# A change to a kernel

A Trainium2 kernel in raw Bass. Each change is traced through the code before it is run; then its result is given, and at the end why.

## The inputs

From the reference program:

~~~python
D_MODEL = 1024
BATCH = 1
SEQ = 512
DEPTH = 1
LRU_WIDTH = 1024
LRU_BLOCKS = 16
LRU_BLOCK_W = LRU_WIDTH // LRU_BLOCKS
CONV_WIDTH = 4
LRU_C = 8.0
HEAD_DIM = 64
N_Q_HEADS = 16
N_KV_HEADS = 4
Q_PER_KV = N_Q_HEADS // N_KV_HEADS
ATTN_WIDTH = N_Q_HEADS * HEAD_DIM
KV_WIDTH = N_KV_HEADS * HEAD_DIM
WINDOW = 128
BLOCK = 128
ROPE_THETA = 10000.0
D_FF = 2816
MACARON_SCALE = 0.5
NORM_EPS = 1e-6
MASK_VALUE = -1e30
IN_WIDTH = 2 * LRU_WIDTH + ATTN_WIDTH + 2 * KV_WIDTH + 2 * D_MODEL
IN_SPLITS = (
    LRU_WIDTH,
    2 * LRU_WIDTH,
    2 * LRU_WIDTH + ATTN_WIDTH,
    2 * LRU_WIDTH + ATTN_WIDTH + KV_WIDTH,
    2 * LRU_WIDTH + ATTN_WIDTH + 2 * KV_WIDTH,
    2 * LRU_WIDTH + ATTN_WIDTH + 2 * KV_WIDTH + D_MODEL,
)
DEPTH_2 = 2
GRID_W = 64
CTX_LEN = 256
N_EVEN = (DEPTH_2 + 1) // 2
N_ODD = DEPTH_2 // 2
EPS = 1e-6
FOURIER_GROUPS = 4
FOURIER_GROUP_DIM = 128
FOURIER_WIDTH = FOURIER_GROUPS * FOURIER_GROUP_DIM
CONV_GROUPS = 4
CONV_WIDTH_2 = 512
CONV_K = 3
def setup_inputs(seed=0):
    out = dict(first_inputs(seed))
    for name, value in second_inputs(seed + 1).items():
        if name != "x":
            out[name + "_2"] = value
    return out
def setup_inputs(seed=0):
    import zlib
    import numpy as np
    out = dict(_drawn_inputs(seed))
    spreads = {}
    factors = {'lru_b_a': 8.0,
     'lru_b_x': 8.0,
     'attn_sinks': 4.373,
     'ffn2_post_g': 2.977,
     'ctx_2': 4.66,
     'b_mod_2': 4.467,
     'norm_mix_g_2': 6.726,
     'norm_ffn_g_2': 35.295,
     'q_norm_g_2': 64.0,
     'k_norm_g_2': 64.0,
     'sink_logit_2': 8.0,
     'b_router_g_2': 64.0,
     'b_router_e_2': 64.0}
    for name, (base, spread) in spreads.items():
        noise = np.random.default_rng([zlib.crc32(name.encode()), seed]).standard_normal(out[name].shape)
        drawn = base * np.exp(spread * noise) if base else spread * noise
        out[name] = __import__('jax').numpy.asarray(drawn.astype(out[name].dtype))
    for name, factor in factors.items():
        out[name] = (out[name] * factor).astype(out[name].dtype)
    return out
~~~

## The kernel

This version passes the check below. Parts that the changes do not touch are left out, as marked.

~~~python
from contextlib import ExitStack
import numpy as np
import concourse.bass as bass
from concourse import mybir
F32 = mybir.dt.float32
F32R = mybir.dt.float32r
I32 = mybir.dt.int32
U32 = mybir.dt.uint32
ACT = mybir.ActivationFunctionType
ALU = mybir.AluOpType
AX = mybir.AxisListType
P = 128
D = 1024
KT = D // P
S = 512
C = 256
SC = S + C
# ... lines 18 to 23 left out
NE = 32
NG = 4
EF = 512
MB = 64
NBMAX = -(-2 * SC // MB) + NE
TABW = NBMAX + 1
# ... lines 30 to 37 left out
XBR, QT, KV, VT, GA, GATE, GL, PL, PA, OUT1 = 0, 8, 16, 18, 20, 28, 36, 44, 52, 60
# ... lines 39 to 61 left out
    rounds, loads, plan, at = 1, 0, {}, {"w": 0, "d": 0}
# ... lines 63 to 72 left out
CONSTS = [("ident", 128), ("ones", 128), ("swap1", 128), ("swap2", 128), ("headsum", 128), ("before", 128),
          ("mask1", 256), ("mask2", 384), ("eps", 1), ("half", 1), ("gdesc", NG), ("edesc", NE), ("head", 4 * P), ("of_head", 32), ("tri_lt", NE), ("tri_le", NE), ("count", max(TABW, MB)), ("spread", MB), ("tok", 2 * TT), ("thr", 16)]
DFT = [("cs_d", 2 * P), ("c_ctx", 2 * C), ("s_ctx", 2 * C), ("c_lat", 4 * S), ("s_lat", 4 * S)]
def offsets(fields):
    at, out = 0, {}
# ... lines 78 to 84 left out
def program(nc, d):
    ctx = ExitStack()
    with ctx:
        def sb(name, shape, dt=F32):
            return ctx.enter_context(nc.sbuf_tensor(name, shape, dt))
        def sem(name):
            return ctx.enter_context(nc.semaphore(name))
# ... lines 92 to 102 left out
        w_low = [sb(f"w_low{s}", [P, SLOT], F32R) for s in range(2)]
        u_split = sb("u_split", [P, KT * SC], F32R)
        u_high = u_split[:, 0:KT * S].rearrange("p (k t) -> p k t", k=KT)
        u_low = sb("u_low", [P, KT, S], F32R)
        w_high = sb("w_high", [P, 2, PIECE], F32R)
        act_high = sb("act_high", [P, FT, S], F32R)
        act_low = sb("act_low", [P, FT, S], F32R)
        sb("big_rest", [P, BIG - 2 * FT * S])
        tabs_split = sb("tabs_split", [P, 4, S], F32R)
        cxt = cxt_s[:, :].rearrange("p (k t) -> p k t", k=KT)
        lat = sb("lat", [P, KT, S])
        vecs = sb("vecs", [P, VEC_N])
        consts = sb("consts", [P, CONST_N])
        mod = sb("mod", [P, 2, 6, KT, 2])
        amod = sb("amod", [P, 2, 2, 2, KT])
        half_g = sb("half_g", [P, 2, KT])
        lam8 = sb("lam8", [P, 8, KT])
        small = sb("small", [P, 96])
        rs = sb("rs", [P, SC])
        tmp = sb("tmp", [P, 4, S])
# ... lines 123 to 184 left out
        ac = part(24 * SC, [TT, 2 * P])
        u2_low = u_split[:, :].rearrange("p (k t) -> p k t", k=KT)
        y_at = 16 * SC - FT * S
        y_low = flat[1][:, y_at:y_at + KT * SC].rearrange("p (k t) -> p k t", k=KT)
        u2_high = y_low
        y_high = flat[0][:, 0:KT * SC].rearrange("p (k t) -> p k t", k=KT)
        ring_at = 24 * SC - FT * S, FT * S - PIECE
        assert TT * 2 * P >= PIECE and 24 * SC + TT * 2 * P + DFT_AT["c_lat"][0] <= FT * S + ring_at[1]
        even_ring = [flat[1][:, a:a + PIECE] for a in ring_at]
        ffn_ring = [w_high[:, h, :] for h in range(2)]
        dft = part(24 * SC + TT * 2 * P, [DFT_AT["c_lat"][0]])
        csd = dft[:, 0:2 * P]
        c_ctx = dft[:, 2 * P:2 * P + 2 * C].rearrange("p (l t) -> p l t", l=2)
        s_ctx = dft[:, 2 * P + 2 * C:2 * P + 4 * C].rearrange("p (l t) -> p l t", l=2)
        c_lat = ar_f[:, 0:4 * S].rearrange("p (l t) -> p l t", l=4)
        s_lat = tmp[:, :, :]
        sq_out = part(m0_at + 2 * D, [KT, S])
        assert att2 <= FT * S and KT * SC <= ring_at[0]
        h_high, h_low = flat[1][:, 0:KT * SC].rearrange("p (k t) -> p k t", k=KT), u2_low
        wslot = [part(2048 * c, [2048]) for c in range(6)]
        wside = [v[:, 0:2048] for v in slot] + [ar_f[:, c * 2048:(c + 1) * 2048] for c in range(2)] + \
            [v[:, :, :].rearrange("p a t -> p (a t)") for v in (tabs, tmp)]
        m0 = 6 * 2048
        xg = part(m0, [D])
        xT = part(m0 + D, [KT, MB])
        hsil = part(m0 + D + EF, [EF])
        hmul = part(m0 + 2 * D, [EF])
        hT = part(m0 + 2 * D + EF, [EF // P, MB])
        ysb = part(m0 + 2 * D + EF + 256, [D])
        scal = part(m0 + 3 * D + 256 + EF, [12, TT])
        third_at = m0 + 3 * D + 256 + EF + 12 * TT
        wthird = [ar_u[:, c * 2048:(c + 1) * 2048] for c in (0, 2, 1)] + [part(third_at + c * 2048, [2048]) for c in range(3)]
        wsets = [wslot, wside, wthird]
        rotated = 10
        assert m0 == m0_at
        yrows = [[part((2 * t + x) * D, [D]) for x in range(2)] for t in range(TT)]
        row_bufs = [xg] + [part(third_at + n * D, [D]) for n in range(2)] + [part(m0 + D, [D])]
        rt = third_at + 2 * D
        lg = part(rt, [TT, ROUTE])
        lgT = part(m0 + D, [SC])
        ge = part(rt + 216, [TT, NG])
        gsel = part(rt + 240, [TT, NG])
        ecand = part(rt + 264, [TT, NE])
        elog = part(rt + 456, [TT, NE])
        oh = [part(rt + 648 + 192 * n, [TT, NE]) for n in range(2)]
        choices = part(rt + 648, [2, TT, NE])
        both = part(rt + 1032, [TT, NE])
        picked = part(rt + 1032, [2, TT, NE])
        rank = part(rt + 1224, [TT, NE])
        over = part(rt + 1416, [TT, NE])
        wr = part(rt + 1608, [KT, ROUTE])
        nbb = part(rt + 1968, [P])
        cmpb = part(rt + 2096, [TABW + 1])
        col = part(rt + 2096 + TABW + 1, [8])
        pos_f = part(rt + 2200, [2, 2, TT])
        place = part(rt + 2200 + 4 * TT, [2, TT])
        at_place = part(m0 + D, [2 * TT, P])
        in_block = part(m0 + D + 2 * TT * P, [2 * TT, TABW])
        used, tab_f = (part(rt + 2200 + 6 * TT + TABW * n, [TABW]) for n in range(2))
        tab_u = sb("tab_u", [P, TABW], U32)
        out_u = sb("out_u", [P, TABW], U32)
        idx_u = sb("idx_u", [P, 1], U32)
        put_u = sb("put_u", [P, 1], U32)
        exp_i = sb("exp_i", [1, TABW + 2], I32)
        two_banks = [ctx.enter_context(nc.psum_tensor(f"bank{2 * i}_{2 * i + 1}", [P, 1024], F32)) for i in range(2)]
        bank = [two_banks[i // 2][:, (i % 2) * 512:(i % 2 + 1) * 512] for i in range(4)]
        bank += [ctx.enter_context(nc.psum_tensor(f"bank{i}", [P, 512], F32)) for i in range(4, 8)]
        loaded, vecs_loaded, x_loaded = sem("loaded"), sem("vecs_loaded"), [sem(f"x_loaded{n}") for n in range(4)]
        small_loaded, dft_loaded = sem("small_loaded"), sem("dft_loaded")
        wload = [sem(f"wload{s}") for s in range(2)]
        full = [sem(f"full{j}") for j in range(4)]
        free = [sem(f"free{j}") for j in range(4)]
        phase_done = sem("phase_done")
        mod_load = [sem(f"mod_load{h}") for h in range(2)]
        mod_done, crow_loaded, crow_ready, tabs_loaded = (sem(n) for n in ("mod_done", "crow_loaded", "crow_ready", "tabs_loaded"))
        an_ready, lat_ready, vh_ready, v_ready = (sem(n) for n in ("an_ready", "lat_ready", "vh_ready", "v_ready"))
        sqk_ready, pair_ready, pair_summed = (sem(n) for n in ("sqk_ready", "pair_ready", "pair_summed"))
        sqd_ready, acc_ready = (sem(n) for n in ("sqd_ready", "acc_ready"))
        silu_ready, scaled_ready = sem("silu_ready"), sem("scaled_ready")
        sq_ready, ssum_ready, std_ready, u_ready = (sem(n) for n in ("sq_ready", "ssum_ready", "std_ready", "u_ready"))
        cond_ready, cxt_loaded, csq_ready = sem("cond_ready"), sem("cxt_loaded"), sem("csq_ready")
        wh_ready, wh_used, wl_ready = sem("wh_ready"), sem("wh_used"), sem("wl_ready")
        mh_ready, mu_ready, mx_ready = (sem(n) for n in ("mh_ready", "mu_ready", "mx_ready"))
        un_ready, ah_ready, act_ready = (sem(n) for n in ("un_ready", "ah_ready", "act_ready"))
        xc_ready, roped = sem("xc_ready"), sem("roped")
        lin_full, lin_free = sem("lin_full"), sem("lin_free")
        gx_ready, decay_ready, msq_ready, mult_ready = (sem(n) for n in ("gx_ready", "decay_ready", "msq_ready", "mult_ready"))
        rcol_full, rcol_ready = sem("rcol_full"), sem("rcol_ready")
        gate_ready = sem("gate_ready")
        rope_full, rope_free = sem("rope_full"), sem("rope_free")
        qsq_ready, qsum_full, qstd_ready, qn_ready = (sem(n) for n in ("qsq_ready", "qsum_full", "qstd_ready", "qn_ready"))
        qrec_ready, qspread_full = sem("qrec_ready"), sem("qspread_full")
        s_full, s_evac, max_ready = (sem(n) for n in ("s_full", "s_evac", "max_ready"))
        exp_ready, t_full, t_evac = (sem(n) for n in ("exp_ready", "t_full", "t_evac"))
        rec_ready, rec_full, rec_copied, o_full, o_evac = (sem(n) for n in ("rec_ready", "rec_full", "rec_copied", "o_full", "o_evac"))
        ac_full, ac_ready, dft_full = (sem(n) for n in ("ac_full", "ac_ready", "dft_full"))
        mrg_ready = sem("mrg_ready")
        routing = {n: sem(n) for n in ("lg_full", "lg_copied", "exps_in", "exps", "routed", "route_sums", "expert", "table",
                                       "xt_tr", "xt_cp", "xt_out", "y_last", "got0", "got1", "sum_ready", "sum_tr", "sum_read")}
        moe = [routing | {n: sem(f"{n}_{l}") for n in
                          ("gathered", "xt_full", "xt_ready", "gate_full",
                           "up_full", "sg_ready", "h_ready", "htp_full", "ht_ready", "y_ready", "y_written",
                           "w2_done")} for l in range(2)]
        mload = [[sem(f"mload{g}_{l}") for g in range(3)] for l in range(2)]
# ... lines 289 to 295 stand in the diff
        def loads(l, b, g):
            if b % 3 == 0:
                return mload[l][g], 32 * (b // 3 + 2)
            if b % 3 == 1:
                return sload[l][g], 32 * (b // 3 + 2)
            return tload[g], 32 * ((rotated // 3) * l + b // 3 + 1)
        ROUTED = "onehot", "nblk", "cmp"
        ROUTE_SUMS = "logits", "counts", "ranks", "starts", "exp_row", "tab_full"
        def routed(l, step):
            return (len(ROUTED) + 2 * TT) * l + ROUTED.index(step) + 1
        def placed(l, n):
            return (len(ROUTED) + 2 * TT) * l + len(ROUTED) + n
        def route_sum(l, step):
            return len(ROUTE_SUMS) * l + ROUTE_SUMS.index(step) + 1
        EARLY_ROWS = 4
        class Phase:
            def __init__(self, eng):
                self.eng, self.n = eng, 0
            def end(self):
                self.n += 1
                self.eng.drain().then_inc(phase_done, 1)
                self.eng.wait_ge(phase_done, 4 * self.n)
        UNITS = 4 * KT
        Y_ORDER = [0, 4, 5, 1, 6, 7, 2, 3]
        R_EO, L_EO, W_EO = plan["even_out"][0], plan["even_out"][1], PIECES_BEFORE["even_out"]
        HALVES = [slice(h * PIECE, (h + 1) * PIECE) for h in range(2)]
        def in_ring(p):
            return flat[0][:, FT * S - (4 - p) * PIECE:FT * S - (3 - p) * PIECE] if p in (2, 3) else even_ring[p % 2]
        R_EI, L_EI, W_EI = plan["even_in"][0], plan["even_in"][1], PIECES_BEFORE["even_in"]
        STREAMS = (0, 0, S), (1, S, C)
        def out_ring(p):
            return hx[:, 0:PIECE] if p == 0 else even_ring[p % 2]
        def unit(second, U):
            n, kv, i = U // 8, U // 4 % 2, U % 4
            lo, hi = max(n - 1, 0), (min(n + 1, LT - 1) if second else n) + 1
            return 4 * kv + i, n, kv, lo, hi, (lo - n + 1) * P, hi - lo + (2 if second else 0)
        def turned(second, U, g=0):
            return (UNITS if second else 0) + sum(-(-2 * unit(second, u)[6] // 4) for u in range(U)) + g
        HEAD_TILES = [kt2[:, x, a:b] for x in range(2) for a, b in ((0, S), (S, SC))] + [qt2[:, x, :] for x in range(KT)]
        ROTATED = [0, 2] + list(range(4, 4 + KT))
        NORMS = f[0:8, 4:7, :]
        R_QKV, L_QKV, W_QKV = plan["qkv"][0], plan["qkv"][1], PIECES_BEFORE["qkv"]
        SQ_DONE = 2 * KT
        def width(T):
            return HEAD_TILES[T].shape[1]
        def qkv_ring(p):
            return flat[1][:, KT * SC + p % 4 * PIECE:KT * SC + (p % 4 + 1) * PIECE]
        def ffn_piece(q):
            if q < 4 * GU_ROUNDS:
                j = q % 4
                return j // 2, slice((j % 2) * PIECE, (j % 2 + 1) * PIECE), q % 4
            T, p = divmod(q - 4 * GU_ROUNDS, DOWN_PIECES)
            return T % 2, slice(p * PIECE, min((p + 1) * PIECE, SLOT)), q % 4
        def ring_of(p):
            return p if p < 4 else p % 2
        def piece_at(p):
            return p % 4 // 2, slice((p % 2) * PIECE, (p % 2 + 1) * PIECE)
        R_MIX, W_MIX = plan["mixer"][0], PIECES_BEFORE["mixer"]
        ATT_STEPS = 3 * (UNITS + 3)
        R_WO, L_WO, W_WO = plan["wo"][0], plan["wo"][1], PIECES_BEFORE["wo"]
# ... lines 356 to 366 left out
        def _(sp):
# ... lines 368 to 373 left out
            def stream(name, its, first=0):
                r0, l0, c0 = plan[name]
                with sp.Fori(first, its) as i:
                    for s in range(2):
                        sp.wait_ge(full[2 * s + 1], r0 + i)
                        sp.dma_start(slot[s][:, 0:CHUNK],
                                     d["w"][bass.ds(c0 + 2 * i + s, 1)].rearrange("a p n -> (a p) n")).then_inc(wload[s], 16)
            def stream_down(name):
                r0, l0, c0 = plan[name]
                with sp.Fori(0, 2) as i:
                    for t in range(4):
# ... lines 385 to 389 left out
                        sp.dma_start(slot[s][:, :],
                                     d["wd"][bass.ds(c0 + 4 * i + t, 1)].rearrange("a p n -> (a p) n")).then_inc(wload[s], 16)
            def stream_paired(name, its):
                r0, l0, c0 = plan[name]
                with sp.Fori(0, its) as i:
                    for s in range(2):
# ... lines 396 to 398 left out
                        sp.dma_start(slot[s][:, 0:CHUNK],
                                     d["w"][bass.ds(c0 + 2 * i + s, 1)].rearrange("a p n -> (a p) n")).then_inc(wload[s], 16)
            def stream_experts(l):
# ... lines 402 to 406 left out
                def load(c, e, n=0, wanted=None):
                    dst = wsets[n][c].rearrange("p (k f) -> p k f", k=4 if c < 4 else 2)
                    src = (w1, w3, w2)[c // 2][bass.ds(e + l * NE, 1), c % 2].rearrange("e p k f -> (e p) k f")
                    sp.dma_start(dst, src, cond=wanted).then_inc((mload[l], sload[l], tload)[n][GROUP[c]], 16)
                def block_of(b, done, n=0):
                    e = sp.value_load(exp_i[0:1, bass.ds(b, 1)], min_val=0, max_val=NE - 1)
# ... lines 413 to 438 left out
                last = sp.value_load(exp_i[0:1, TABW:TABW + 1], min_val=15, max_val=NBMAX - 1)
                pairs = sp.value_load(exp_i[0:1, TABW + 1:TABW + 2], min_val=2, max_val=NBMAX // 2 - rotated // 2)
# ... lines 441 to 458 left out
                for b in range(3, rotated):
                    block_of(b, b - 2, b % 3)
                block_of(rotated, rotated - 2, 1)
                block_of(rotated + 1, rotated, 0)
                with sp.Fori(1, pairs) as i:
                    block_of(2 * i + rotated, 2 * i + rotated - 1, 1)
                    block_of(2 * i + rotated + 1, 2 * i + rotated, 0)
                with sp.Fori(2 * pairs + rotated, last + 1) as b:
                    block_of(b, b, 1)
                sp.wait_ge(q["gate_full"], last + 1)
# ... lines 469 to 482 left out
            for t in range(LT):
                sp.wait_ge(moe[1]["sum_read"], TT + t + 1)
                sp.dma_start(d["out"][:, :, t * P:(t + 1) * P], lat[:, :, t * P:(t + 1) * P]).then_inc(stored, 16)
            sp.wait_ge(stored, 16 * LT)
        @block.tensor
        def _(pe):
            phase = Phase(pe)
            norms = [0]
            def split_products(out, piece, low, high, ready, first, last, free_piece=True, low_ready=None):
                n = len(high)
                for k in range(n):
                    if ready:
                        ready(k)
# ... lines 496 to 501 left out
                for k in range(n):
                    mm = nc.tensor.matmul(out, piece[1][k], high[k], start=False, stop=(last and k == n - 1))
# ... lines 504 to 512 left out
            def opening(J, r0, w0, piece):
# ... lines 514 to 518 left out
                for k in range(KT):
                    pe.wait_ge(v_ready, KT * J + k + 1)
                    last = k == KT - 1
                    for j in range(3):
# ... lines 523 to 525 left out
                        if last:
                            mm.then_inc(wh_used, 1)
                        if j < 2:
                            mm = nc.tensor.matmul(bank[j][:, :], wl[k], uh[k], start=False, stop=last)
                            if last:
# ... lines 531 to 539 left out
            def gate_up(n, J):
# ... lines 541 to 552 left out
                with pe.Fori(1, GU_ROUNDS) as i:
                    for j in range(4):
                        tile(j, w0 + j + 1 + i * 4, r0 + i)
            def split_round(name, i, w0, parts, ready, rings=ffn_ring, js=range(4)):
                r0, _, _ = plan[name]
                for j in js:
# ... lines 559 to 562 left out
                    split_products(bank[j][:, :], piece, *parts[j], ready[j], True, True).then_inc(full[j], 1)
            def split_dense(name, its, w0, parts, ready, rings=ffn_ring):
                with pe.Fori(0, its) as i:
                    split_round(name, i, w0, parts, ready, rings)
            def down(n):
                r0, _, _ = plan[f"down{n}"]
                w0 = PIECES_BEFORE[n]
                with pe.Fori(0, 2) as i:
# ... lines 571 to 589 left out
            def both_opening(w0, r0, ring, high, low0):
# ... lines 591 to 593 left out
                for k in range(KT):
                    pe.wait_ge(mu_ready, low0 + k + 1)
                    at, first, last = slice(k * P, (k + 1) * P), k == 0, k == KT - 1
                    for h in range(2):
# ... lines 598 to 600 left out
                        if last:
                            mm.then_inc(wh_used, 1)
                        for st, a, n in STREAMS:
                            mm = nc.tensor.matmul(bank[2 * h + st][:, 0:n], w_low[0][:, HALVES[h]][:, at], high[:, k, a:a + n],
                                                  start=False, stop=last)
                            if last:
# ... lines 607 to 692 left out
            def moe_layer(l):
# ... lines 694 to 705 left out
                def rows(t):
# ... lines 707 to 711 left out
                for t in range(EARLY_ROWS):
                    rows(t)
# ... lines 714 to 718 left out
                nc.tensor.matmul(bank[3][:, 0:nt * NE], const("before"), flat_both, start=True, stop=False)
# ... lines 720 to 727 left out
                for t in range(EARLY_ROWS, nt):
                    rows(t)
# ... lines 730 to 736 left out
                lo, hi = slice(0, MB), slice(MB, 2 * MB)
                def spread_x(b, part, fetched):
                    pe.wait_ge(q["gathered"], 16 * fetched)
                    nc.tensor.matmul(bank[2][:, 0:MB], xg[part, 0:D:KT], ident[part, part], start=True, stop=True)
                    for k in range(1, KT):
                        tr = nc.tensor.transpose(bank[2][:, k * MB:(k + 1) * MB], xg[part, k:D:KT], ident[part, part])
# ... lines 743 to 763 left out
                def out(b, held, first=False):
                    w, landed = held
                    pe.wait_ge(q["ht_ready"], b + 1)
                    if not first:
                        pe.wait_ge(q["y_ready"], b)
# ... lines 769 to 776 left out
                def spread_h(b):
                    pe.wait_ge(q["h_ready"], b + 1)
                    nc.tensor.matmul(bank[6][:, 0:MB], hmul[hi, 0:EF:EF // P], ident[hi, hi], start=True, stop=True)
                    for k in range(1, EF // P):
                        tr = nc.tensor.transpose(bank[6][:, k * MB:(k + 1) * MB], hmul[hi, k:EF:EF // P], ident[hi, hi])
                    tr.then_inc(q["htp_full"], 1)
                pe.wait_ge(q["expert"], l + 1)
                last = pe.value_load(exp_i[0:1, TABW:TABW + 1], min_val=15, max_val=NBMAX - 1)
                pairs = pe.value_load(exp_i[0:1, TABW + 1:TABW + 2], min_val=2, max_val=NBMAX // 2 - rotated // 2)
# ... lines 786 to 791 left out
                for b in range(rotated):
                    block(b, rotating(b), (hi, lo)[b % 2], (b + 1) // 2 + 1, b == 0)
                with pe.Fori(0, pairs) as i:
                    block(2 * i + rotated, in_side(i + 5), hi, i + rotated // 2 + 1)
                    block(2 * i + rotated + 1, in_main(i + 6), lo, i + rotated // 2 + 2)
                with pe.Fori(pairs + rotated // 2, last + 1 - pairs - rotated // 2) as n:
                    block(n + pairs + rotated // 2, in_side(n), lo, n + 2)
# ... lines 799 to 850 left out
            def mixer_tile(t, lo, hi, ready=None):
# ... lines 852 to 855 left out
                for n in range(2 * KT):
# ... lines 857 to 859 left out
                    if ready and n % 2 == 0:
                        ready(n // 2)
# ... lines 862 to 931 left out
            with pe.Fori(1, 4) as i:
# ... lines 933 to 1098 left out
        def _(act):
            phase = Phase(act)
            norms = [0]
            def squares(src, u, a=0, last=True, after=None):
                for k in range(KT):
# ... lines 1104 to 1106 left out
                    if last:
# ... lines 1108 to 1118 left out
            def junction(J, g, high_of, ready, from_x=False):
                for k in range(KT):
# ... lines 1121 to 1124 left out
                    nc.scalar.activation(high_of(k), lat[:, k, :], ACT.Copy, scale=g[:, k:k + 1]).then_inc(ready, 1)
# ... lines 1126 to 1235 left out
                nc.scalar.activation(u_high[:, x:x + 4, at], f[:, x:x + 4, at], ACT.Copy).then_inc(mh_ready, 1)
            def att_rows(second, G):
                N = (UNITS // 4 if second else 0) + G
                act.wait_ge(rec_full, 2 * N + 1)
                nc.scalar.activation(rec_rows, bank[7][0:8, 0:P], ACT.Copy).then_inc(rec_copied, 1)
            def att_spread(second, G):
                N = (UNITS // 4 if second else 0) + G
                act.wait_ge(rec_full, 2 * N + 2)
                if N:
                    act.wait_ge(o_evac, N)
                nc.scalar.activation((rec2 if second else rec1).rearrange("p i q -> p (i q)"), bank[7][:, :], ACT.Copy).then_inc(rec_copied, 1)
            def moe_layer(l):
                q, nt = moe[l], TILES_OF[l]
                act.dma_start(wr, d["wr"][l]).then_inc(small_loaded, 16)
                shifts(l, 1, 8 + 2 * l, nt == TT)
                act.wait_ge(q["lg_full"], l + 1)
                i = nc.scalar.activation(lgT[0:ROUTE, 0:S], bank[2][0:ROUTE, :], ACT.Copy)
                if nt == TT:
                    i = nc.scalar.activation(lgT[0:ROUTE, S:SC], bank[3][0:ROUTE, 0:C], ACT.Copy)
                i.then_inc(q["lg_copied"], 1)
                act.wait_ge(q["exps_in"], 2 * l + 1)
                nc.scalar.activation(ge[:, 0:nt, :], ge[:, 0:nt, :], ACT.Exp).then_inc(q["exps"], 1)
                def rows(t):
                    row = row_bufs[t % len(row_bufs)]
                    act.wait_ge(q["xt_tr"], TT * l + t + 1)
                    if t > 0 and t % len(row_bufs) == 0:
                        act.wait_ge(q["xt_out"], 16 * (TT * l + t))
                    nc.scalar.activation(row[:, 0:512], bank[0][:, :], ACT.Copy)
                    nc.scalar.activation(row[:, 512:D], bank[1][:, :], ACT.Copy).then_inc(q["xt_cp"], 1)
                    act.wait_ge(q["xt_cp"], TT * l + t + 1)
                    act.dma_start(d["rows"][l][t * P:(t + 1) * P, :], row).then_inc(q["xt_out"], 16)
                for t in range(EARLY_ROWS):
                    rows(t)
                act.wait_ge(q["exps_in"], 2 * l + 2)
                nc.scalar.activation(scal[:, 5, 0:nt], scal[:, 4, 0:nt], ACT.Exp).then_inc(q["exps"], 1)
                for t in range(EARLY_ROWS, nt):
                    rows(t)
                def silu(b, first=False):
                    act.wait_ge(q["gate_full"], b + 1)
                    if not first:
                        act.wait_ge(q["h_ready"], b)
                    nc.scalar.activation(hsil[MB:2 * MB, :], bank[0][0:MB, :], ACT.Silu).then_inc(q["sg_ready"], 1)
                def copy_y(b, rows, written=None):
                    act.wait_ge(q["w2_done"], b + 1)
                    if written is not None:
                        act.wait_ge(q["y_written"], 16 * written)
                    nc.scalar.activation(ysb[rows, 0:EF], bank[4][0:MB, :], ACT.Copy)
                    nc.scalar.activation(ysb[rows, EF:D], bank[4][MB:2 * MB, :], ACT.Copy).then_inc(q["y_ready"], 1)
                lo, hi = slice(0, MB), slice(MB, 2 * MB)
                act.wait_ge(q["expert"], l + 1)
                last = act.value_load(exp_i[0:1, TABW:TABW + 1], min_val=15, max_val=NBMAX - 1)
                pairs = act.value_load(exp_i[0:1, TABW + 1:TABW + 2], min_val=2, max_val=NBMAX // 2 - rotated // 2)
                for b in range(rotated):
                    silu(b, b == 0)
                    copy_y(b, (lo, hi)[b % 2], b // 2 if b > 0 and b % 2 == 0 else None)
                with act.Fori(0, pairs) as i:
                    silu(2 * i + rotated)
                    copy_y(2 * i + rotated, lo, i + rotated // 2)
                    silu(2 * i + rotated + 1)
                    copy_y(2 * i + rotated + 1, hi)
# ... lines 1296 to 1302 stand in the diff
                        act.wait_ge(q[f"got{t % 2}"], 32 * ((TT * l + t) // 2))
                    for x in range(2):
                        rows_of = d["yb"][l][x * SC + t * P:x * SC + t * P + P, :]
                        act.dma_start(yrows[t][x], rows_of).then_inc(q[f"got{t % 2}"], 16)
                if l == 0:
                    for p in range(4):
                        qkv_high(p)
                    for t in range(nt):
                        act.wait_ge(q["sum_read"], t + 1)
                        src = lat[:, :, t * P:(t + 1) * P] if t < LT else cxt[:, :, (t - LT) * P:(t - LT + 1) * P]
                        nc.scalar.activation(u2[:, :, t * P:(t + 1) * P], src, ACT.Square).then_inc(sq_ready, 1)
                phase.end()
            halves = [slice(h * PIECE, (h + 1) * PIECE) for h in range(2)]
            def mixer_high(p):
                s, at = piece_at(p)
                used = p - 3 if p < 6 else p - 1
                high(s, at, ring_of(p), 16 * (plan["mixer"][1] + p // 4 + 1), W_MIX + used, hi_ring, lows=True)
            def mixer_first():
                for p in range(2):
                    mixer_high(p)
            act.wait_ge(vecs_loaded, 16)
            ffn(1, 0, "ffn1_pre_g", 0, mixer_first)
            act.wait_ge(mod_done, len(MOD_OF[1]))
            act.dma_start(tabs[:, 0:2, :], d["rope"][:, 0:2, :]).then_inc(tabs_loaded, 16)
            for p in (2, 3):
                mixer_high(p)
            junction(1, vec("mix_pre_g"), lambda k: u_high[:, k, :], vh_ready)
            std()
            ba, bx = vec("lru_b_a"), vec("lru_b_x")
            def raw(x):
                act.wait_ge(full[x % 4], done(QT + x))
                nc.scalar.activation(qk1[:, x, :], bank[x % 4][:, :], ACT.Copy).then_inc(free[x % 4], 1)
            def values(t):
                if t == VT:
                    act.wait_ge(rcol_ready, 1)
                act.wait_ge(full[t % 4], done(t))
                for at in range(2):
                    n = 2 * (t - VT) + at
                    x = nc.scalar.activation(v1[:, n, :], bank[t % 4][:, at * C:(at + 1) * C], ACT.Copy, scale=rs_col[:, n:n + 1])
                x.then_inc(free[t % 4], 1)
            def lru_gates(t):
                act.wait_ge(lin_full, t + 1)
                if t > 3:
                    act.wait_ge(gx_ready, t - 3)
                nc.scalar.activation(gr[:, t, :], bank[4][:, :], ACT.Sigmoid, bias=ba[:, t:t + 1])
                nc.scalar.activation(gi[:, t % 4, :], bank[5][:, :], ACT.Sigmoid, bias=bx[:, t:t + 1]).then_inc(lin_free, 1)
            def decays(first, last):
                for t in range(first, last):
                    nc.scalar.activation(xbr[:, t, 0:S], gr[:, t, :], ACT.Exp, scale=lam8[:, 1, t:t + 1])
                act.drain()
                for t in range(first, last):
                    if t > 3:
                        act.wait_ge(msq_ready, t - 3)
                    nc.scalar.activation(gr[:, t, :], gr[:, t, :], ACT.Tanh, scale=lam8[:, 0, t:t + 1])
                    nc.scalar.activation(tmp[:, t % 4, :], xbr[:, t, 0:S], ACT.Square).then_inc(decay_ready, 1)
            def roots():
                for t in range(KT):
                    act.wait_ge(msq_ready, t + 1)
                    nc.scalar.activation(gr[:, t, :], gr[:, t, :], ACT.Sqrt).then_inc(mult_ready, 1)
            def tanh_half(t, v):
# ... lines 1363 to 1452 left out
            squares(cxt[:, :, :], u2, S, last=False)
# ... lines 1454 to 1466 left out
            def even_chunk(c, i=0, more=True):
                s = c % 2
                for h in range(2):
# ... lines 1470 to 1472 left out
                    for st, a, n in STREAMS:
                        j = 2 * h + st
                        act.wait_ge(full[j], R_EI + 1 + c + i * 2)
                        nc.scalar.activation(pt[:, bass.ds(4 * i + 2 * c + h, 1), a:a + n].rearrange("p a t -> p (a t)"), bank[j][:, 0:n],
# ... lines 1477 to 1479 left out
            with act.Fori(1, 3) as i:
# ... lines 1481 to 1586 left out
        def _(dve):
# ... lines 1588 to 1807 left out
            def moe_layer(l):
# ... lines 1809 to 1867 left out
                nthr = -(-2 * SC // 2 // MB)
# ... lines 1869 to 1881 left out
                nc.vector.tensor_scalar(ovi, ovi, MB.bit_length() - 1, None, ALU.logical_shift_right)
# ... lines 1883 to 1891 left out
                nc.vector.scalar_tensor_tensor(elv, start, float(MB), rkv, ALU.mult, ALU.add)
# ... lines 1893 to 1901 left out
                nc.vector.scalar_tensor_tensor(place[:, :, 0:nt], blk, -float(MB), row, ALU.mult, ALU.add)
# ... lines 1903 to 1906 left out
                for t in range(nt):
                    for x in range(2):
                        nc.vector.tensor_scalar(in_block[:, 2 * t + x, :], const("count")[:, 0:TABW], pos_f[:, 1, x, t:t + 1],
                                                const("tok")[:, x * TT + t:x * TT + t + 1], ALU.is_equal, ALU.mult)
                        nc.vector.tensor_scalar(at_place[:, 2 * t + x, :].rearrange("p (n r) -> p n r", n=2),
                                                const("spread").unsqueeze(1).to_broadcast([P, 2, MB]), place[:, x, t:t + 1], None,
# ... lines 1913 to 1916 left out
                nc.vector.tensor_scalar(exp_i[0:1, TABW + 1:TABW + 2], bank[7][0:1, TABW:TABW + 1], -1.0 - rotated, None, ALU.add)
# ... lines 1918 to 1926 left out
                nc.vector.tensor_tensor(tab_u[0:MB, :], used[0:MB, :], tab_f[0:MB, :], ALU.add)
                nc.vector.tensor_tensor(tab_u[MB:P, 0:TABW - 1], used[MB:P, 1:TABW], tab_f[MB:P, 1:TABW], ALU.add)
                nc.vector.tensor_scalar(out_u[0:MB, :], used[0:MB, :], 0.0, None, ALU.add)
                nc.vector.tensor_scalar(out_u[MB:P, 0:TABW - 1], used[MB:P, 1:TABW], 0.0, None, ALU.add)
# ... lines 1931 to 1934 left out
                def mul(b, first=False):
# ... lines 1936 to 1939 left out
                    nc.vector.tensor_tensor(hmul[MB:2 * MB, :], hsil[MB:2 * MB, :], bank[0][MB:2 * MB, :], ALU.mult).then_inc(q["h_ready"], 1)
                def copy_h(b):
                    dve.wait_ge(q["htp_full"], b + 1)
                    nc.vector.tensor_copy(hT, bank[6][:, 0:EF // P * MB]).then_inc(q["ht_ready"], 1)
                dve.wait_ge(q["expert"], l + 1)
                last = dve.value_load(exp_i[0:1, TABW:TABW + 1], min_val=2, max_val=NBMAX - 1)
# ... lines 1946 to 1952 left out
                with dve.Fori(2, last + 1) as b:
# ... lines 1954 to 2216 left out
            head_normed(9)
            rope(8)
            head_normed(10)
            head_normed(11)
            rope(9)
            rope(10)
            nc.vector.tensor_scalar(minus_sinks, vec("sinks2"), -1.0, None, ALU.mult)
            dve.drain()
            for U in range(UNITS + 10):
                if U > 10 and U % 4 == 3:
                    att_outputs(True, U // 4 - 2)
                if U < UNITS:
                    att_stats(True, U)
                if U == 0:
                    rope(11)
                if UNITS <= U < UNITS + 2:
                    wo_low(2 * (U - UNITS))
                    wo_low(2 * (U - UNITS) + 1)
                if U > 0 and U % 4 == 0 and U <= UNITS:
                    att_recips(True, U // 4 - 1)
                if U > 12 and U % 4 == 1:
                    att2_split(U // 4 - 3)
            for T in range(KT):
                dve.wait_ge(full[T % 4], R_WO + T // 4 + 1)
                nc.vector.scalar_tensor_tensor(lat[:, T, :], bank[T % 4][:, :], mod[:, 1, 2, T, 0:1], lat[:, T, :], ALU.mult,
                                               ALU.add).then_inc(free[T % 4], 1)
                if T % 2 and T < 4:
                    wo_low(T + 3)
                    wo_low(T + 4)
                if 1 < T:
                    dve.wait_ge(sq_ready, SQ_DONE + TT + T)
                    if T > 2:
                        dve.drain()
                    x = nc.vector.tensor_tensor(sq_out[:, 0, :], sq_out[:, 0, :], sq_out[:, T - 1, :], ALU.add)
            x.then_inc(acc_ready, 1)
            mod_norm(1, 1, False)
            moe_layer(1)
        @block.gpsimd
        def _(pool):
            phase = Phase(pool)
            def moe_layer(l):
                q, nt = moe[l], TILES_OF[l]
                pool.wait_ge(q["table"], l + 1)
                pool.wait_ge(q["xt_out"], 16 * (TT * l + nt))
                def gather_rows(rows, places):
                    pool.indirect_dma_start(out=rows, out_offset=None, in_=d["rows"][l],
                                            in_offset=bass.IndirectOffsetOnAxis(ap=places, axis=0),
                                            bounds_check=SC - 1, oob_is_err=False).then_inc(q["gathered"], 16)
                def gather_pair(m):
                    if m > 0:
                        pool.wait_ge(q["xt_full"], 2 * m)
                    gather_rows(xg, tab_u[:, 2 * m:2 * m + 1])
                def gather_next(b):
                    pool.wait_ge(q["xt_full"], b)
                    nc.gpsimd.tensor_copy(idx_u[:, :], tab_u[:, bass.ds(b, 1)])
                    pool.drain()
                    gather_rows(xg, idx_u[:, :])
                def gather(b):
                    pool.wait_ge(q["xt_full"], b)
# ... lines 2276 to 2317 stand in the diff
                pool.wait_ge(wh_ready, count)
                nc.gpsimd.tensor_tensor(w_low[s][:, at], slot[s][:, at], rings[ring][:, 0:at.stop - at.start].bitcast(F32),
                                        ALU.subtract).then_inc(wl_ready, 1)
            def mod_loads(n):
                first = 0 if n == 1 else len(MOD_OF[1])
                for m in range(first, first + len(MOD_OF[n])):
                    if m > 1:
                        pool.wait_ge(mod_done, m - 1)
                    pool.dma_start(mslot[m % 2], d["wm"][(MOD_OF[1] + MOD_OF[2])[m] // 2]).then_inc(mod_load[m % 2], 16)
            halves = [slice(h * PIECE, (h + 1) * PIECE) for h in range(2)]
            pool.wait_ge(x_loaded[3], 16)
            mod_loads(1)
            pool.wait_ge(full[(PA - 1) % 4], done(PA - 1))
            mod_loads(2)
            for h in range(2):
                low(0, halves[h], h, W_EI + 5 + h, even_ring)
            with pool.Fori(1, 3) as i:
                for c in range(2):
                    for h in range(2):
                        low(1 - c, halves[h], h, W_EI + 2 * c + h + 3 + i * 4, even_ring)
            for h in range(2):
                low(1, halves[h], h, W_EI + 15 + h, even_ring)
            phase.end()
            for p in range(KT):
                pool.wait_ge(wh_ready, W_EO + p + 1)
                s, at = p // 2 % 2, HALVES[p % 2]
                nc.gpsimd.tensor_tensor(w_low[s][:, at], slot[s][:, at], out_ring(p).bitcast(F32), ALU.subtract).then_inc(wl_ready, 1)
            moe_layer(0)
            moe_layer(1)
def tiles(w):
    n = w.shape[1] // P
    t = w.reshape(KT, P, n, P).transpose(2, 1, 0, 3).reshape(n // 2, 2, P, KT * P)
    return t.transpose(0, 2, 1, 3).reshape(n // 2, P, CHUNK)
def moving(w):
    return w.reshape(KT, P, C).transpose(1, 0, 2).reshape(1, P, CHUNK)
def columns(v):
    return np.ascontiguousarray(v).reshape(-1, P).T
def fields(named, spec):
    return np.ascontiguousarray(np.concatenate([named[n].reshape(P, w) for n, w in spec], 1))
def rope_table(pos, freqs):
    ang = pos.astype(np.float32)[:, None] * freqs.astype(np.float32)[None, :]
    return np.cos(ang), np.sin(ang)
def constants():
    p = np.arange(P)
    out = {"ident": np.eye(P), "ones": np.ones((P, P)), "headsum": p[:, None] // HD == p[None, :] // HD,
           "swap1": p[:, None] == (p ^ (HD // 2))[None, :], "swap2": p[:, None] == (p ^ (HD // 4))[None, :],
           "before": p[:, None] < p[None, :]}
    i, s1, s2 = p[:, None], np.arange(2 * P)[None, :], np.arange(3 * P)[None, :]
    out["mask1"] = np.where((P + i - s1 >= 0) & (P + i - s1 < P), 0.0, NEG)
    out["mask2"] = np.where(np.abs(s2 - P - i) <= P, 0.0, NEG)
    out["eps"] = np.full((P, 1), EPS)
    out["half"] = p[:, None] // MB
    out["head"] = p[:, None, None] == 2 * np.arange(4)[:, None] + p // HD
    out["of_head"] = 2 * np.arange(4)[:, None] + (p // HD)[:, None, None] == np.arange(8)[None, :]
    out["gdesc"] = np.tile(np.arange(NG, 0, -1), (P, 1))
    out["edesc"] = np.tile(np.arange(NE, 0, -1), (P, 1))
    e = np.arange(NE)
    out["tri_lt"], out["tri_le"] = np.tile(e[:, None] < e, (P // NE, 1)), np.tile(e[:, None] <= e, (P // NE, 1))
    at = np.arange(MB)
    out["spread"] = np.tile(at // 4 + 16 * (at % 4), (P, 1))
    out["count"] = np.tile(np.arange(max(TABW, MB)), (P, 1))
    place = np.arange(2)[:, None] * SC + P * np.arange(TT)
    out["tok"] = 1 + p[:, None] + place.reshape(1, -1)
    out["thr"] = np.tile(MB * np.arange(16), (P, 1))
# ... lines 2382 to 2392 left out
def fourier():
# ... lines 2394 to 2396 left out
    def rows(m):
        return m.reshape(-1, P, m.shape[1]).transpose(1, 0, 2).reshape(P, -1)
    (cd, sd), (cc, sc), (cl, sl) = pair(P), pair(C), pair(S)
    out = {"cs_d": np.concatenate([cd, sd], 1), "c_ctx": rows(cc), "s_ctx": rows(-sc), "c_lat": rows(cl), "s_lat": rows(-sl)}
    return fields({k: v.astype(np.float32) for k, v in out.items()}, DFT)
def kernel(**inputs):
# ... lines 2403 to 2444 left out
    d["rows"] = [nc.dram_tensor(f"rows{l}", (t, D), F32, kind="Internal").ap() for l, t in enumerate((SC, S))]
# ... lines 2446 to 2450 left out
~~~

## The check

Each version is built for the chip and then run in the instruction-level simulator with its race detector on. The run must end, and the outputs must be finite and agree with the reference within bounds. A version can fail by a data race, a semaphore race, a deadlock, NaN or inf, wrong values, a read of memory that it has not written, or a refusal by the build. The simulator fills memory that was never written with NaN and refuses most reads of bytes that still belong to an earlier tile.

## Change 1, to the kernel above

~~~diff
--- before.py
+++ after.py
@@ -289,7 +289,7 @@
         sload = [[sem(f"sload{g}_{l}") for g in range(3)] for l in range(2)]
         tload = [sem(f"tload{g}") for g in range(3)]
         mdone = [[sem(f"mdone{c}_{l}") for c in range(2)] for l in range(2)]
-        stored = sem("stored")
+        stored, last_out = sem("stored"), sem("last_out")
         block = ctx.enter_context(nc.Block())
         TILES_OF = [TT, LT]
         GROUP = (0, 1, 0, 1, 2, 2)
@@ -1296,7 +1296,7 @@
                 with act.Fori(pairs + rotated // 2, last + 1 - pairs - rotated // 2) as n:
                     silu(n + pairs + rotated // 2)
                     copy_y(n + pairs + rotated // 2, lo, n)
-                act.wait_ge(q["y_last"], l + 1)
+                act.wait_ge(q["y_last"], 16 * (l + 1))
                 phase.end()
                 for t in range(nt):
                     if t > 1:
@@ -2276,42 +2276,40 @@
                     nc.gpsimd.tensor_copy(idx_u[0:MB, :], tab_u[0:MB, bass.ds(b, 1)])
                     pool.drain()
                     gather_rows(xg[0:MB, :], idx_u[0:MB, :])
-                def scatter_rows(rows, places):
+                def scatter_rows(rows, places, written="y_written"):
                     pool.indirect_dma_start(out=d["yb"][l], out_offset=bass.IndirectOffsetOnAxis(ap=places, axis=0), in_=rows,
-                                            in_offset=None, bounds_check=2 * SC - 1, oob_is_err=False).then_inc(q["y_written"], 16)
+                                            in_offset=None, bounds_check=2 * SC - 1, oob_is_err=False).then_inc(q[written], 16)
                 def scatter_pair(m):
                     if m > 0:
                         pool.wait_ge(q["y_written"], 16 * m)
                     pool.wait_ge(q["y_ready"], 2 * m + 2)
                     scatter_rows(ysb, out_u[:, 2 * m:2 * m + 1])
-                def scatter_next(b, m):
+                def scatter_next(at, ready, m):
                     pool.wait_ge(q["y_written"], 16 * m)
-                    pool.wait_ge(q["y_ready"], b + 2)
-                    nc.gpsimd.tensor_copy(put_u[:, :], out_u[:, bass.ds(b, 1)])
+                    pool.wait_ge(q["y_ready"], ready)
+                    nc.gpsimd.tensor_copy(put_u[:, :], out_u[:, bass.ds(at, 1)])
                     pool.drain()
                     scatter_rows(ysb, put_u[:, :])
-                def scatter(b, at, m):
-                    pool.wait_ge(q["y_written"], 16 * m)
-                    pool.wait_ge(q["y_ready"], b + 1)
-                    nc.gpsimd.tensor_copy(put_u[0:MB, :], out_u[0:MB, bass.ds(at, 1)])
-                    pool.drain()
-                    scatter_rows(ysb[0:MB, :], put_u[0:MB, :])
                 gather_pair(0)
                 pool.wait_ge(q["expert"], l + 1)
                 last = pool.value_load(exp_i[0:1, TABW:TABW + 1], min_val=15, max_val=NBMAX - 1)
                 pairs = pool.value_load(exp_i[0:1, TABW + 1:TABW + 2], min_val=2, max_val=NBMAX // 2 - rotated // 2)
                 for m in range(1, rotated // 2 + 1):
                     gather_pair(m)
-                    scatter_pair(m - 1)
-                with pool.Fori(0, pairs) as i:
-                    gather_next(2 * i + rotated + 2)
-                    scatter_next(2 * i + rotated, i + rotated // 2)
-                with pool.Fori(pairs + rotated // 2, last + 1 - pairs - rotated // 2) as n:
-                    at = nc.s_assert_within(n + pairs + rotated // 2, 14, NBMAX - 1)
-                    gather(at + 1)
-                    scatter(n + pairs + rotated // 2, at, n)
-                    pool.wait_ge(q["y_written"], 16 * n + 16)
-                pool.drain().then_inc(q["y_last"], 1)
+                    if m < rotated // 2:
+                        scatter_pair(m - 1)
+                with pool.Fori(rotated // 2 - 1, pairs + rotated // 2 - 1) as m:
+                    scatter_next(2 * m, 2 * m + 2, m)
+                    gather_next(2 * m + 4)
+                with pool.Fori(pairs + rotated // 2 - 1, last + 1 - pairs - rotated // 2 - 1) as m:
+                    b = m + pairs + rotated // 2 + 1
+                    gather(nc.s_assert_within(b + 1, 15, NBMAX))
+                    scatter_next(nc.s_assert_within(2 * m, 12, NBMAX - 2), b, m)
+                nc.gpsimd.tensor_copy(put_u[0:MB, :], out_u[0:MB, bass.ds(last, 1)])
+                pool.drain()
+                pool.wait_ge(q["y_ready"], last + 1)
+                pool.sem_inc(last_out, 1)
+                scatter_rows(ysb[0:MB, :], put_u[0:MB, :], "y_last")
                 phase.end()
                 phase.end()
             def low(s, at, ring, count, rings=ffn_ring):
~~~

### Trace

1. The diff, hunk by hunk.
- Hunk 1: a new semaphore `last_out`.
- Hunk 2: ScalarE waits for `y_last >= 16 * (l + 1)` instead of `l + 1`.
- Hunk 3, all GpSimd: `scatter_rows` takes a semaphore name; `scatter_next` takes `at`, `ready`, `m`; the half-height `scatter` goes; scatters move one pair later; a final scatter of `ysb[0:MB]` through `put_u[0:MB]` increments `y_last` by 16; `pool.sem_inc(last_out, 1)` is added; the in-loop `wait_ge(y_written, 16 * n + 16)` and `drain().then_inc(y_last, 1)` go. Touched, among others: `ysb`, `put_u`, `idx_u`, `out_u`, `xg`, `d["yb"][l]`, `y_written`, `y_ready`, `gathered`, `xt_full`.

2. Constants. `MB` = 64, `NBMAX` = 24 + 32 = 56, `TABW` = 57, `rotated` = 10. Write p for `pairs` and P = p + 5. Blocks 0 to 2P-1 run in pairs; singles run from 2P to `last`. The third loops have `last + 1 - 2P` trips on TensorE and ScalarE, and GpSimd's new one has the same count. The printed line computes `pairs` from a PSUM value with `-1.0 - rotated`; the rest is left out. With the minima `last` = 15 and p = 2, the singles are 14 and 15, two trips. A halving of (blocks - 11) gives the same p = 2 for 15 or 16 blocks, so one or two trips are the cases to run.

3. Gather counts. Old: `gather_pair(0..5)`, `gather_next(2i + 12)` for i < p, `gather(at + 1)` from 2P+1. New: `gather_pair(0..5)`; m from 4 to p+3 gives `gather_next(12)` up to `gather_next(2p + 10)` = 2P; the third loop starts at m = P-1, b = 2P, `gather(2P + 1)`, and ends at b = `last`, `gather(last + 1)`. The sequence is identical, so TensorE's `fetched` values still match.

4. Deadlock in the reordered loop? First trip m = 4: `scatter_next(8, 10, 4)` waits `y_written >= 64` (pairs 0 to 3, issued in the static loop) and `y_ready >= 10`. Block 9 needs the spread of block 10 at most, fetched = 6, which is `gather_pair(5)`, already issued. `copy_y(8)` waits `y_written >= 64`, met. Then `gather_next(12)` waits `xt_full >= 12`; block 10 spreads block 11 with fetched 6. `copy_y(10)` waits `y_written >= 80`, from scatter 4, issued just before. Trip m = 5 waits `y_ready >= 12`; block 11 spreads block 12 with fetched 7, issued in trip 4. No cycle appears.

5. Third loop, p = 2, P = 7, first trip m = 6, b = 14. `gather(15)` waits `xt_full >= 15`, then `scatter_next(12, 14, 6)`: pair 6 (blocks 12, 13), waits `y_written >= 96`, `y_ready >= 14`, and raises `y_written` to 112. ScalarE's `copy_y(14, lo, 7)` waits `y_written >= 112` before overwriting `ysb[lo]`. That wait closes the write-after-read.

6. Second trip, `last` = 15: m = 7, b = 15, `scatter_next(14, 15, 7)`. It waits `y_written >= 112`, `y_ready >= 15`, and scatters all of `ysb` by column 14 of `out_u`. The low half holds block 14. The high half still holds block 13's rows, and `out_u[MB:P, 14]` = `used[MB:P, 15]`, the places of block 15. So block 13's rows land on block 15's rows of `yb`. ScalarE's `copy_y(15, lo, 8)` waits `y_written >= 128`, the completion of that scatter, before it increments `y_ready` to 16. The final scatter waits `y_ready >= last + 1` = 16, so it is issued after the stale write has landed and overwrites exactly those places, provided `used` is equal in both partition halves, as the pair path requires. Values end correct. A third trip would use `at` = 2m = 16 for block 15, wrong, but step 2 suggests at most two trips; the lines that decide are left out.

7. The bounds: first trip b+1 = 15 and 2m = 12 match `s_assert_within(b + 1, 15, NBMAX)` and `(2 * m, 12, NBMAX - 2)`. Column 56 lies within `TABW` = 57.

8. The final scatter's index copy. After the loop: `nc.gpsimd.tensor_copy(put_u[0:MB, :], out_u[0:MB, bass.ds(last, 1)])`, then `drain`, then `wait_ge(y_ready, last + 1)`. Who last reads `put_u`? The instruction directly before on GpSimd is `scatter_rows(ysb, put_u[:, :])` of the last trip, an indirect DMA whose offsets are `put_u`. In `scatter_next` every rewrite of `put_u` is preceded by `wait_ge(y_written, 16 * m)`, the completion of the previous scatter; the removed `scatter` had the same wait first. The new copy has no such wait. With `last` = 14 the last trip issues scatter 6 (`y_written` 96 to 112) and the copy follows at once; the last wait on `y_written` that GpSimd passed was `y_written >= 96`. The wait that would order it transitively, `y_ready >= 15` through `copy_y(14)`'s wait on 112, stands after the copy, not before.

9. Does queue order close it? The Trainium skill, page "GPSIMD Engine Reference", states that consecutive Pool instructions are no barrier between the Q7 cores: each core starts the next instruction once its share of the previous one is done. Descriptors come from a pair of cores, while the copy writes partitions 0 to 63 from four cores. The Trainium skill, page "DMA: Bandwidth & Descriptors", names the completion semaphore as the ordering a kernel author has. The `drain` stands after the copy, so it cannot order the copy behind the DMA's read. The write of `put_u[0:64]` and the scatter's read of it are unordered in the code on every schedule, in layer 0 already.

10. `y_last`. It comes from `routing`, shared by both layers: 16 after layer 0, 32 after layer 1, matching `16 * (l + 1)`. It is now raised by a DMA only. Earlier scatters are covered: `copy_y(last)` waited for all of them on `y_written`, and ScalarE itself passed that wait. ScalarE's `y_last` wait precedes its `phase.end()`, so the `yb` reads and reuse of `ysb` follow the final scatter.

11. `sem_inc(last_out, 1)`: no printed line waits on `last_out`; it reaches 2 and orders nothing, in particular not the copy in step 8. It takes one more semaphore. Whether the builder accepts the call is not shown.

12. Weighing. Counts, deadlock and values close in steps 3 to 7 and 10. The one open fault is the write-after-read on `put_u` between the last in-loop scatter and the final `tensor_copy`, present on every schedule and met at the end of the first expert layer. A wrong column on a third trip would come second and depends on unseen lines. The forecast is a data race on `put_u`; the remaining chance of a pass lies in the detector treating the offsets as consumed at issue in queue order.

Verdict before the run: it fails with a data race (chance of passing: 38 in 100).

### Result

The version failed with a data race.

~~~text
RaceCondition: Single-core race (core 0)
WRITE(put_u) without proper synchronization with prior op READ(put_u) that updates y_written_0 to 256, but this WRITE only waited on y_written_0 >= 240.
Prior Instruction I-15845 :  PL DMACopy out=[dt.float32@yb0_set:[[1024, 1536], [1, 1024]]] in=[dt.float32@big_set+15104:[[22560, 128], [1, 1024]], dt.uint32@put_u_set:[[1, 128], [1, 1]], R[Pool_val_1535_15843]] queue=qPoolDynamic mode=Copy oob_is_err=False cce_op=AluOpType.bypass single_packet=False ant_dge_precooked=False  update:S[y_written_0]+=16
Current Instruction I-15854 :  PL TensorCopy out=[dt.uint32@put_u_set:[[1, 64], [1, 1]]] in=[dt.uint32@out_u_set:R[Pool_tmp_15857][[57, 64], [1, 1]]] 
~~~

## Trying a fix

Step 8 found it: I-15854 is the final `tensor_copy` into `put_u`, I-15845 the last in-loop scatter raising `y_written_0` to 256, the passed wait 240. The copy needs ordering behind 256; `y_ready >= last + 1` supplies it through `copy_y(last)`, so that wait belongs before the copy.

~~~diff
--- before.py
+++ after.py
@@ -2306,7 +2306,7 @@
                     gather(nc.s_assert_within(b + 1, 15, NBMAX))
                     scatter_next(nc.s_assert_within(2 * m, 12, NBMAX - 2), b, m)
+                pool.wait_ge(q["y_ready"], last + 1)
                 nc.gpsimd.tensor_copy(put_u[0:MB, :], out_u[0:MB, bass.ds(last, 1)])
                 pool.drain()
-                pool.wait_ge(q["y_ready"], last + 1)
                 pool.sem_inc(last_out, 1)
                 scatter_rows(ysb[0:MB, :], put_u[0:MB, :], "y_last")
~~~

ScalarE raises `y_ready` to `last + 1` only after `y_written >= 16 * (last - pairs - 5)`, exactly the count of all in-loop scatters, so the copy follows the last read of `put_u`. The `drain` still separates copy and final scatter, and no wait is added; the moved wait newly holds back only the copy and the `drain`, which increment no semaphore, so no deadlock arises. The remaining risks are a third single-block trip with a wrong column, and a detector that does not follow the order through ScalarE; both look small. Chance of passing: 85 in 100.

The patched version passed the check.

The pass confirms that with the `y_ready` wait in front, the copy into `put_u` is ordered through ScalarE behind the last in-loop scatter; the doubt about the detector following that order is gone. The patch cures the fault with no added wait. It gives up the overlap of this copy and its `drain` with the last block. A third single-block trip stays unproven, and the patched version was not run on a chip.

## Why change 1 failed

The deciding rule comes from the message: a rewrite of an offset tile has to be ordered behind the completion of the DMA that reads it. Before the change, `scatter_next` and `scatter` each waited for `y_written >= 16 * m` ahead of their copy into `put_u`.

On a chip (not run) harm is possible but unsettled: consecutive Pool instructions are no barrier between Q7 cores, as step 9 cites.

The trace in hindsight. Step 8 decided it, and its finding holds. Its example is false: `last` = 14 lies below the `min_val=15` of GpSimd's `value_load`, and the 15 blocks of step 2 would mean that same `last`. At the minimum, `last` = 15 with p = 2, the last trip is m = 7, which waits for 112 and ends at 128; the gap is the same there. The limit of two trips in steps 2 and 6 rested on left-out lines, and step 3 took TensorE's waits from partly unprinted code. The failing run settles step 12's doubt: the detector counts the offset read as open until the scatter's completion is waited for. The build accepts `sem_inc(last_out, 1)`, which step 11 left open. The patched version keeps `2 * m` as the column in the third loop, so the wrong column suspected on a third trip did not show with these inputs.

To carry over. When an indirect DMA is peeled out of a loop, check that the copy which fills its offset tile is ordered behind the completion of the previous indirect DMA reading that tile, for example by a wait on its count or on a semaphore raised after that count, or writes a separate tile; a drain or wait placed after the copy does not order it.
